# A change to a kernel

A Trainium2 kernel in Tile. Each change is traced through the code before it is run; then its result is given, and at the end why.

## The inputs

From the reference program:

~~~python
D_MODEL = 1024
BATCH = 1
SEQ = 256
DEPTH = 2
GRID_W = 64
CTX_LEN = 256
N_MIXERS = 2
N_ATTN_LAYERS = (DEPTH + N_MIXERS - 1) // N_MIXERS
N_RET_LAYERS = DEPTH // N_MIXERS
HEAD_DIM = 64
N_HEADS = D_MODEL // HEAD_DIM
N_KV_HEADS = N_HEADS // 4
GQA_GROUP = N_HEADS // N_KV_HEADS
WINDOW = 128
ATTN_BLOCK = 128
ATTN_PROJ = (N_HEADS + 2 * N_KV_HEADS) * HEAD_DIM
RET_HEADS = D_MODEL // 256
RET_QK_DIM = D_MODEL // RET_HEADS
RET_V_DIM = 2 * D_MODEL // RET_HEADS
RET_VWIDTH = 2 * D_MODEL
RET_CHUNK = 128
RET_PROJ = 2 * D_MODEL + 2 * RET_VWIDTH
D_FF = -(-8 * D_MODEL // (3 * 256)) * 256
ROPE_BASE = 10000.0
EPS = 1e-6
NEG_INF = -1e30
CHUNK = 64
WIN_CHUNKS = WINDOW // CHUNK
BAND = (WIN_CHUNKS + 1) * CHUNK
ATTN_WIDTH = D_MODEL // 2
N_Q_HEADS = ATTN_WIDTH // HEAD_DIM
N_KV_HEADS_2 = N_Q_HEADS // 4
KV_WIDTH = N_KV_HEADS_2 * HEAD_DIM
LRU_WIDTH = D_MODEL
LRU_BLOCKS = 16
LRU_BLOCK = LRU_WIDTH // LRU_BLOCKS
CONV_WIDTH = 4
LRU_C = 8.0
N_MEM = 256
def setup_inputs(seed=0):
    out = dict(first_inputs(seed))
    for name, value in second_inputs(seed + 1).items():
        if name != "x":
            out[name + "_2"] = value
    return out
def setup_inputs(seed=0):
    import zlib
    import numpy as np
    out = dict(_drawn_inputs(seed))
    spreads = {}
    factors = {'norm1_g': 6.348,
     'norm2_g': 5.336,
     'attn_q_norm': 8.0,
     'attn_k_norm': 8.0,
     'attn_sink': 8.0,
     'ret_gn_g': 8.0,
     'gate_bias_2': 3.754,
     'attn_sinks_2': 200.0,
     'lru_ba_2': 64.0,
     'lru_bx_2': 200.0,
     'mem_norm_2': 8.0,
     'ffn1_norm_2': 8.0,
     'w_attn_out_2': 12.498,
     'conv_w_2': 7.709,
     'conv_b_2': 64.0,
     'lru_wa_2': 8.0,
     'lru_wx_2': 24.435,
     'lru_lambda_2': 8.0,
     'ffn2_norm_2': 8.0,
     'w_lru_out_2': 2.852}
    for name, (base, spread) in spreads.items():
        noise = np.random.default_rng([zlib.crc32(name.encode()), seed]).standard_normal(out[name].shape)
        drawn = base * np.exp(spread * noise) if base else spread * noise
        out[name] = jnp.asarray(drawn.astype(out[name].dtype))
    for name, factor in factors.items():
        out[name] = (out[name] * factor).astype(out[name].dtype)
    return out
~~~

## The kernel

This version passes the check below. Parts that the changes do not touch are left out, as marked.

~~~python
from contextlib import ExitStack
import numpy as np
import concourse.bass as bass
import concourse.tile as tile
from concourse import mybir
F32 = mybir.dt.float32
F32R = mybir.dt.float32r
BF16 = mybir.dt.bfloat16
AF = mybir.ActivationFunctionType
ALU = mybir.AluOpType
AX = mybir.AxisListType
PSUM = bass.MemoryType.PSUM
D = 1024
KC = 8
T = 256
NF = 22
EPS = 1e-6
NEG = -1e30
HP = []
for _c in range(8):
    HP += [_c, _c + 4] if _c < 4 else [_c + 4, _c + 8]
HP2 = []
for _c in range(4):
    HP2 += [_c, _c + 4]
FFN_GROUPS = [2] + [1] * 20
MIX_EARLY_G = 4
LAG = 2
class _Vec:
    def __init__(self):
        self.n = 0
        self.at = {}
    def add(self, name, n):
        self.at[name] = (self.n, n)
        self.n += n
# ... lines 35 to 61 left out
VEC = _vec_table()
def _groups(n, gs):
    out, m = [], 0
    for g in gs:
        out.append(list(range(m, m + g)))
        m += g
    assert m == n, (m, n)
    return out
def _order_proj(nk, groups, m0=0):
    return [(k, m0 + m) for grp in groups for k in range(nk) for m in grp]
def _order_ffn(ms_groups):
    o = []
    for grp in ms_groups:
        for k in range(KC):
            for m in grp:
                o += [(k, m), (k, NF + m)]
    return o
G_QKV_K = [[0, 1]]
G_PAIR8 = [[0, 1], [2, 3], [4, 5], [6, 7]]
G_WO = [[0, 1], [2, 3], [4], [5, 6, 7]]
G_OUT = [[0, 1], [2, 3], [4, 5], [6], [7]]
G_RET_OUT = [[0, 1, 2, 3], [4, 5], [6], [7]]
G_DOWN = [[m] for m in range(8)]
G_DOWN_XC = [[m] for m in range(6)] + [[6, 7]]
G_FFN = _groups(NF, FFN_GROUPS + [1] * (NF - sum(FFN_GROUPS)))
G_FFN_H = [_groups(11, [2] + [1] * 9), [[m + 11 for m in g] for g in _groups(11, [1] * 11)]]
def _tiles(parts):
    sel = []
    for w, order in parts:
        k, m = w.shape
        t = w.reshape(k // 128, 128, m // 128, 128).transpose(0, 2, 1, 3)
        ks = np.array([a for a, _ in order])
        ms = np.array([b for _, b in order])
        sel.append(t[ks, ms])
    s = np.concatenate(sel)
    n = s.shape[0]
    assert n % 16 == 0, n
    return np.ascontiguousarray(s.reshape(n // 16, 16, 128, 128).transpose(0, 2, 1, 3)).reshape(n // 16, 128, 2048)
def _feat(v):
    v = np.asarray(v)
    return v.reshape(-1, 128).T
def _cols_by_heads(w, heads, hd):
    k = w.shape[0]
    return np.ascontiguousarray(w.reshape(k, -1, hd)[:, heads].reshape(k, -1))
def _rope_ang(n, head_dim):
    axis = head_dim // 2
    inv = (np.float32(10000.0) ** (-np.arange(0, axis, 2, dtype=np.float32) / np.float32(axis))).astype(np.float32)
    row = (np.arange(n) // 64).astype(np.float32)
    col = (np.arange(n) % 64).astype(np.float32)
    return row[:, None] * inv, col[:, None] * inv
# ... lines 112 to 146 left out
CONST = _const_tables()
CONST_COMMON = ["ident"]
CONST_A = ["cos0", "sin0", "rot", "sel", "wmask"]
CONST_R = ["cos1", "sin1", "rdist"]
CONST_M = ["alibi"]
def _const_pack(names):
    return np.ascontiguousarray(np.concatenate([CONST[n] for n in names], 1))
def _const_at(names):
    at, o = {}, 0
    for n in names:
        at[n] = (o, CONST[n].shape[1])
        o += CONST[n].shape[1]
    return at, o
# ... lines 160 to 175 left out
def _prepare(inp):
    f = {k: np.asarray(v) for k, v in inp.items()}
    a = {}
    def fm(x):
        return np.ascontiguousarray(x.T.reshape(KC, 128, T).transpose(1, 0, 2)).reshape(128, KC * T)
# ... lines 181 to 193 left out
    wo = f["attn_w_o"][0].reshape(16, 64, D)[HP].reshape(D, D)
    a["wo"] = _tiles([(wo, _order_proj(KC, G_WO))])
# ... lines 196 to 237 left out
    vec = {"c": _feat(f["c"][0]), "c_ctx": _feat(f["c_ctx"]), "final": _feat(f["final_norm_2"]),
           "gn": _feat(f["ret_gn_g"][0])}
    rep = lambda v: np.broadcast_to(np.asarray(v).reshape(1, -1), (128, np.asarray(v).size))
    vec["qgain"] = np.tile(f["attn_q_norm"][0], 2)[:, None]
    vec["kgain"] = np.tile(f["attn_k_norm"][0], 2)[:, None]
# ... lines 243 to 266 left out
class _Kernel:
    def __init__(self, tc, A, out, stop=None):
        self.tc, self.nc, self.A, self.out, self.stop = tc, tc.nc, A, out, stop
    def load(self, dst, src):
        self.nc.sync.dma_start(out=dst, in_=src)
    def load2(self, dst, src):
        self.nc.scalar.dma_start(out=dst, in_=src)
    def split(self, hi, lo, src):
        self.nc.scalar.copy(hi, src)
        self.nc.vector.tensor_tensor(out=lo, in0=src, in1=hi.bitcast(F32), op=ALU.subtract)
    def mm3(self, ps, w, x, start, stop):
        nc = self.nc
        nc.tensor.matmul(ps, lhsT=w[0], rhs=x[0], start=start, stop=False)
        nc.tensor.matmul(ps, lhsT=w[0], rhs=x[1], start=False, stop=False)
        nc.tensor.matmul(ps, lhsT=w[1], rhs=x[0], start=False, stop=stop)
    def v(self, name, i=None, n=1):
        o, w = VEC.at[name]
        if i is None:
            return self.vec[:, o:o + w]
        return self.vec[:, o + i:o + i + n]
    def pool(self, name, **kw):
        return self.tc.tile_pool(name=name, bufs=1, **kw)
    def stream(self, name, first=1):
        return _Stream(self, self.A[name], first)
    def pp(self):
        return self.p_pp.tile([128, 512], F32, name="pp", tag="pp")
    def pa(self):
        return self.p_pa.tile([128, 512], F32, name="pa", tag="pa")
    def rstd_rs(self, acc, inv_n, pool=None):
# ... lines 296 to 302 left out
        ms = self.p_sm.tile([128, 2], F32, name="ms")
        nc.vector.tensor_scalar(out=ms, in0=st[:, 0:4:2], scalar1=inv_n, scalar2=EPS, op0=ALU.mult, op1=ALU.add)
        rs = (pool or self.p_sm).tile([128, 2], F32, name="rs")
        nc.gpsimd.tensor_tensor(out=rs, in0=ms, in1=self.mhalf, op=ALU.pow)
        return rs
    def rstd_ps(self, rs):
        bp = self.pa()
        for t in range(2):
            self.nc.tensor.matmul(bp[:, 128 * t:128 * t + 128], lhsT=rs[:, t:t + 1].to_broadcast([128, 128]),
                                  rhs=self.ident, start=True, stop=True)
        return bp[:, 0:256]
    def rstd_bc(self, rs, pool=None):
        bc = (pool or self.p_sm).tile([128, 256], F32, name="bc", tag="bc")
        self.nc.scalar.copy(bc, self.rstd_ps(rs))
        return bc
    def rstd_steps(self, acc, inv_n, out):
        rs = self.rstd_rs(acc, inv_n)
        yield
        out.append(self.rstd_bc(rs))
        yield
    def sumsq(self, src, pool):
        acc = _Acc(self, pool, "acc", KC)
        for k in range(KC):
            acc.add(src[:, k])
        return acc
    def run(self):
        tc, nc, A = self.tc, self.nc, self.A
        with ExitStack() as es:
            P = lambda name, bufs, **kw: es.enter_context(tc.tile_pool(name=name, bufs=bufs, **kw))
# ... lines 332 to 339 left out
            self.vec = base.tile([128, VEC.n], F32, name="vec")
            self.load(self.vec, A["vec"])
            self.ident = base.tile([128, 128], F32, name="ident")
            self.load(self.ident, A["k_common"])
            self.ones = base.tile([128, 128], F32, name="ones")
            nc.vector.memset(self.ones, 1.0)
            self.mhalf = base.tile([128, 2], F32, name="mhalf")
            nc.vector.memset(self.mhalf, -0.5)
            self.eps = base.tile([128, 1], F32, name="eps")
            nc.vector.memset(self.eps, EPS)
            self.identb = base.tile([128, 128], BF16, name="identb")
            nc.vector.tensor_copy(self.identb, self.ident)
            self.X = base.tile([128, KC, T], F32, name="X")
            self.hh = base.tile([128, KC, 512], F32R, name="hh")
            self.hl = base.tile([128, KC, 512], F32R, name="hl_")
            self.kvd = [self.p_dram.tile([128, 2048], F32, name=f"kvd{l}") for l in range(2)]
            with ExitStack() as e1:
                self.p_b1 = e1.enter_context(tc.tile_pool(name="b1", bufs=1))
# ... lines 358 to 360 left out
    def dump(self, tiles):
        for i, t in enumerate(tiles):
            self.nc.sync.dma_start(out=self.out[:, 2048 * i:2048 * i + 2048], in_=t.rearrange("p k t -> p (k t)"))
    def ada_steps(self, l, groups, pool=None):
        nc = self.nc
        for g in groups:
            ps = self.pp()
            for k in range(KC):
                raw = (self.p_raw.tile([128, 2048], F32, name="raw", tag="raw") if pool is None else
                       pool.tile([128, 2048], F32, name="araw", tag="araw", bufs=3))
                self.load(raw, self.A["ada"][(l * 3 + g) * 8 + k])
                for q in range(4):
                    nc.tensor.matmul(ps[32 * q:32 * q + 32, :], lhsT=self.cact[:, k, :],
                                     rhs=raw[:, 512 * q:512 * q + 512], start=k == 0, stop=k == KC - 1)
                if k < KC - 1:
                    yield
            self.ada_done(l, g, ps, 2)
            yield
    def ada_steps_v(self, l, pool):
        nc = self.nc
        for g in range(3):
            n = 2 if g == 0 else 1
            acc = [pool.tile([128, 2048], F32, name="ada_acc", tag=f"ada_acc{s}") for s in range(n)]
            for k in range(KC):
                raw = self.p_raw.tile([128, 2048], F32, name="raw", tag="raw")
                self.load(raw, self.A["ada"][(l * 3 + g) * 8 + k])
                for s in range(n):
                    c = self.cact[:, k, s:s + 1]
                    if k == 0:
                        nc.scalar.activation(acc[s], raw, AF.Copy, scale=c)
                        continue
                    for h in range(2):
                        o = slice(1024 * h, 1024 * h + 1024)
                        nc.vector.scalar_tensor_tensor(out=acc[s][:, o], in0=raw[:, o], scalar=c, in1=acc[s][:, o],
                                                       op0=ALU.mult, op1=ALU.add)
                if k < KC - 1:
                    yield
            ps = self.pp()
            for s in range(n):
                for q in range(4):
                    nc.tensor.matmul(ps[32 * q:32 * q + 32, :], lhsT=self.units[:, s], rhs=acc[s][:, 512 * q:512 * q + 512],
                                     start=s == 0, stop=s == n - 1)
            self.ada_done(l, g, ps, n)
            yield
    def ada_done(self, l, g, ps, n):
        nc = self.nc
        tr = self.p_b1.tile([128, 512], F32, name="adatr")
        nc.vector.transpose(tr, ps)
        for s in range(n):
            nc.vector.tensor_add(self.ada[l][s][:, 16 * g:16 * g + 16], tr[:, s:512:32],
                                 self.v(f"ada_b{l}", 16 * g, 16))
    def modulated(self, k, hi, lo, src, bc, G, shift):
        nc = self.nc
        u = self.p_sm.tile([128, 256], F32, name="mu", tag="t256", bufs=5)
        if k % 3 == 2:
            nc.vector.tensor_scalar_mul(u, src, G)
        else:
            nc.scalar.activation(u, src, AF.Copy, scale=G)
        t = self.p_sm.tile([128, 256], F32, name="mt", tag="t256", bufs=5)
        nc.vector.tensor_mul(t, u, bc)
        nc.scalar.activation(hi, t, AF.Identity, bias=shift)
        nc.vector.scalar_tensor_tensor(out=lo, in0=t, scalar=shift, in1=hi.bitcast(F32), op0=ALU.add,
                                       op1=ALU.subtract)
    def gained(self, hi, lo, x, g):
        self.nc.scalar.activation(hi, x, AF.Copy, scale=g)
        self.nc.vector.scalar_tensor_tensor(out=lo, in0=x, scalar=g, in1=hi.bitcast(F32), op0=ALU.mult,
                                            op1=ALU.subtract)
    def gain(self, l, s, which, name):
        G = self.p_b1.tile([128, 8], F32, name=f"G{name}")
        self.nc.vector.scalar_tensor_tensor(
            out=G, in0=self.ada[l][s][:, 8 * which:8 * which + 8], scalar=1.0,
            in1=self.v(f"norm{1 if which == 1 else 2}_g{l}"), op0=ALU.add, op1=ALU.mult)
        return G
    def ada_p(self, l, s, which):
        return self.ada[l][s][:, 8 * which:8 * which + 8]
    def norm_mod(self, l, which, s, acc):
        rs = self.rstd_rs(acc, 1.0 / D)
        yield
        bc = self.rstd_ps(rs)
        G, sh = self.gain(l, s, 1 + 3 * which, f"{l}{s}{which}"), self.ada_p(l, s, 3 * which)
        src, o = (self.X, self.C)[s], slice(256 * s, 256 * s + 256)
        for k in range(KC):
            self.modulated(k, self.hh[:, k, o], self.hl[:, k, o], src[:, k], bc, G[:, k:k + 1], sh[:, k:k + 1])
        yield
    def hx(self, k):
        return self.hh[:, k, 0:256], self.hl[:, k, 0:256]
    def hxc(self, k):
        return self.hh[:, k], self.hl[:, k]
    def proj(self, ws, groups, nk, rhs, n, evac, each=None):
        per = 512 // n
        for gi, grp in enumerate(groups):
            nb = (len(grp) + per - 1) // per
            banks = [self.pp() for _ in range(nb)]
            ps = [banks[i // per][:, n * (i % per):n * (i % per) + n] for i in range(len(grp))]
            for k in range(nk):
                x = rhs(k)
                for i in range(len(grp)):
                    first = i % per == 0
                    last = i % per == per - 1 or i == len(grp) - 1
                    self.mm3(ps[i], ws.next(), x, k == 0 and first, k == nk - 1 and last)
                if each is not None:
                    each(gi, k)
            evac(grp, ps, banks)
    def proj_xc(self, ws, grp, nk, rhs, evac):
        tiles = [[ws.next() for _ in grp] for _ in range(nk)]
        for s in range(2):
            banks = [self.pp() for _ in range((len(grp) + 1) // 2)]
            ps = [banks[i // 2][:, 256 * (i % 2):256 * (i % 2) + 256] for i in range(len(grp))]
            for k in range(nk):
                x = tuple(v[:, 256 * s:256 * s + 256] for v in rhs(k))
                for i in range(len(grp)):
                    last = i % 2 == 1 or i == len(grp) - 1
                    self.mm3(ps[i], tiles[k][i], x, k == 0 and i % 2 == 0, k == nk - 1 and last)
            evac(s, grp, ps)
    def block1(self):
        nc, A = self.nc, self.A
        b1 = self.p_b1
        ec = ExitStack()
        self.p_c = ec.enter_context(self.pool("ctx", side="right"))
        self.C = self.p_c.tile([128, KC, T], F32, name="C")
        cact = self.cact = b1.tile([128, KC, 32], F32, name="cact")
        nc.vector.memset(cact, 0.0)
        nc.scalar.activation(cact[:, :, 0:1], self.v("c").unsqueeze(2), AF.Silu)
        nc.scalar.activation(cact[:, :, 1:2], self.v("c_ctx").unsqueeze(2), AF.Silu)
        self.units = b1.tile([128, 2, 32], F32, name="units")
        nc.vector.memset(self.units, 0.0)
        for s in range(2):
            nc.vector.memset(self.units[:, s, s:s + 1], 1.0)
        self.ada = [[b1.tile([128, 48], F32, name=f"ada{l}{s}") for s in range(2)] for l in range(2)]
        with self.pool("start") as pool:
            self.start(pool)
        with self.pool("att") as pool:
            self.attention0(pool)
        if self.stop == "attn":
            self.dump([self.X, self.C])
            return ec.close()
        for _ in self.norm_mod(0, 1, 0, self.acc_x):
            pass
        with self.pool("f0") as pool:
            self.ffn0(pool, self.ada_steps_v(1, pool), self.norm_mod(0, 1, 1, self.acc_c))
        if self.stop == "ffn0":
            self.dump([self.X, self.C])
            return ec.close()
        for _ in self.norm_mod(1, 0, 0, self.acc_x):
            pass
        norm_c = self.norm_mod(1, 0, 1, self.acc_c)
        with self.pool("ret") as pool, ExitStack() as ez:
            self.retention(pool, norm_c, ec, ez)
        if self.stop == "ret":
            return self.dump([self.X])
        for _ in self.norm_mod(1, 1, 0, self.acc_x):
            pass
        g2 = self.ada_p(1, 0, 5)
        ws = self.stream("ffn1")
        with self.pool("f1") as pool:
            self.ffn(pool, ws, None, lambda m: g2[:, m:m + 1], self.v("ffn1_norm0"))
        if self.stop == "ffn1":
            return self.dump([self.X])
    def start(self, pool):
        nc, A = self.nc, self.A
        M = pool.tile([128, KC, T], F32, name="M")
# ... lines 522 to 525 left out
        mhl = [pool.tile([128, KC, T], F32R, name=f"m{n}") for n in "hl"]
        kv = pool.tile([128, 2048], F32, name="kv")
        mk = [self.memkv(pool, M, *mhl, kv, l) for l in range(2)]
        for _ in range(2):
# ... lines 530 to 532 left out
        xn = pool.tile([128, KC, 512], F32, name="xn")
# ... lines 534 to 541 left out
        for _ in range(3):
            next(ada0)
            next(mk[1])
        for _ in ada0:
            pass
        G = [self.gain(0, s, 1, f"0{s}0") for s in range(2)]
        for _ in mk[1]:
            pass
        for k in range(KC):
            for s in range(2):
# ... lines 552 to 555 left out
                t = self.p_sm.tile([128, 256], F32, name="mt", tag="t256", bufs=5)
                nc.vector.tensor_scalar(out=t, in0=x, scalar1=g, scalar2=sh, op0=ALU.mult, op1=ALU.add)
                nc.vector.tensor_tensor(out=lo, in0=t, in1=hi.bitcast(F32), op=ALU.subtract)
    def memkv(self, pool, M, mh, ml, kv, l):
# ... lines 560 to 562 left out
        if l == 0:
            acc = self.sumsq(M, pool)
        ws = self.stream(f"memkv_{l}", 2 if l == 0 else 1)
        def norm(gi, k):
            if l == 0 and k == 4:
                self.rs_mem = self.rstd_rs(acc, 1.0 / D, pool)
            if l == 0 and k == 6:
                self.bc_mem = self.rstd_bc(self.rs_mem, pool)
        def ev(grp, ps, banks):
            o = 256 * grp[0]
            nc.vector.tensor_mul(kv[:, o:o + 512].rearrange("p (a q) -> p a q", a=2),
                                 banks[0].rearrange("p (a q) -> p a q", a=2),
                                 self.bc_mem.unsqueeze(1).to_broadcast([128, 2, 256]))
        for grp in ([0, 1], [2, 3]):
            self.proj(ws, [grp], KC, lambda k: (mh[:, k], ml[:, k]), 256, ev, norm if grp[0] == 0 else None)
            yield
        banks = [self.pp(), self.pp()]
# ... lines 580 to 592 left out
    def softmax_den(self, pool, nb, sums, sink, shape):
        nc = self.nc
        n = int(np.prod(shape))
        if sink is not None:
            v = lambda t: t.rearrange("p (a b) -> p a b", a=shape[0])
            e = pool.tile([128, n], F32, name="es", tag="es", bufs=2)
            nc.vector.tensor_tensor(out=v(e), in0=v(nb), in1=sink.unsqueeze(2).to_broadcast([128] + shape), op=ALU.add)
            nc.scalar.activation(e, e, AF.Exp)
            nc.vector.tensor_add(sums, sums, e)
        ri = pool.tile([128, n], F32, name="ri", tag="ri", bufs=2)
        nc.vector.reciprocal(ri, sums)
        return ri
    def attention0(self, pool):
        nc, A = self.nc, self.A
        at, nw = _const_at(CONST_A)
        ct = pool.tile([128, nw], F32, name="ctA")
        self.load2(ct, A["k_a"])
        cs = lambda n: ct[:, at[n][0]:at[n][0] + at[n][1]]
        maskb = pool.tile([128, 256], BF16, name="maskb")
        nc.vector.tensor_copy(maskb, cs("wmask"))
        nsink = pool.tile([128, 16], F32, name="nsink")
        nc.vector.tensor_scalar_mul(nsink, self.v("sink"), -1.0)
        ws = self.stream("qkv")
        kf = pool.tile([128, 2, 512], F32, name="kf", tag="PTx0")
        ks = pool.tile([128, 2, 2, 512], F32R, name="ks")
        kl = pool.tile([128, 2, 512], F32R, name="kl")
        halves = (slice(0, 64), slice(64, 128))
        qf = pool.tile([128, KC, 512], F32, name="qf")
        V = pool.tile([128, 4, 256], F32, name="V")
        ada = self.ada_steps(0, [1])
        ada_each = lambda gi, k: next(ada, None) if k % 4 == 2 else None
        def gained(ps, dst, gain):
            nc.scalar.activation(dst, ps, AF.Copy, scale=gain)
            sq = pool.tile([128, 512], F32, name="sq5", tag="sq5", bufs=2)
            nc.scalar.activation(sq, ps, AF.Square)
            return sq
        def rope(dst, src):
            rp = self.pa()
            nc.tensor.matmul(rp[:, 0:256], lhsT=cs("rot"), rhs=src, start=True, stop=True)
            t = pool.tile([128, 256], F32, name="rt", tag="rt", bufs=2)
            nc.vector.tensor_mul(t, rp[:, 0:256], cs("sin0"))
            nc.gpsimd.tensor_mul(dst, src, cs("cos0"))
            nc.gpsimd.tensor_add(dst, dst, t)
        def squares(stat, sq, c, last):
            for t in range(4):
                nc.tensor.matmul(stat[32 * t:32 * t + 32, 0:128], lhsT=cs("sel")[:, 32 * c:32 * c + 32],
                                 rhs=sq[:, 128 * t:128 * t + 128], start=c == 0, stop=c == last)
        def rstd(stat, n, name):
            stt = pool.tile([128, 128], F32, name="stt", tag="stt", bufs=1)
            nc.scalar.copy(stt, stat[:, 0:128])
            tp = self.pa()
            nc.tensor.transpose(tp[:, 0:128], stt, self.ident)
            rr = pool.tile([128, 4 * n], F32, name="rr", tag="rr", bufs=1)
            nc.scalar.activation(rr.rearrange("p (r t) -> p r t", t=4),
                                 tp[:, 0:128].rearrange("p (t r) -> p r t", t=4)[:, 0:n], AF.Sqrt, scale=1.0 / 64,
                                 bias=self.eps)
            rs = pool.tile([128, 4 * n], F32, name=name)
            nc.vector.reciprocal(rs, rr)
            return rs
        def ev_k(grp, ps, banks):
            stat = self.pa()
            gs = []
            for i, c in enumerate(grp):
                g = pool.tile([128, 512], F32, name="kg", tag="kg", bufs=2)
# ... lines 657 to 659 left out
            for i, c in enumerate(grp):
                g = gs[i]
                r = pool.tile([128, 256], F32, name="kr", tag="kr", bufs=2)
# ... lines 663 to 672 left out
                for j in range(2):
                    for h in range(2):
                        nc.scalar.copy(ks[halves[h], c, j], kf[halves[j], c])
                    nc.vector.tensor_tensor(out=kl[halves[j], c], in0=kf[halves[j], c],
                                            in1=ks[halves[j], c, j].bitcast(F32), op=ALU.subtract)
        self.proj(ws, G_QKV_K, KC, self.hxc, 512, ev_k, ada_each)
        stat = self.pa()
        def ev_q(grp, ps, banks):
            for i, c in enumerate(grp):
                g = pool.tile([128, 256], F32, name="qg", tag="kr", bufs=2)
                sq = pool.tile([128, 512], F32, name="sq5", tag="sq5", bufs=2)
                nc.scalar.activation(sq, ps[i], AF.Square)
                nc.scalar.activation(g, ps[i][:, 0:256], AF.Copy, scale=self.v("qgain"))
                nc.scalar.activation(qf[:, c, 256:512], ps[i][:, 256:512], AF.Copy, scale=self.v("qgain"))
                squares(stat, sq, c, KC - 1)
                rope(qf[:, c, 0:256], g)
        self.proj(ws, G_PAIR8, KC, self.hxc, 512, ev_q, ada_each)
        for _ in ada:
            pass
        rq = rstd(stat, 16, "rsq")
        rs8 = pool.tile([128, 16, 4], F32, name="rs8")
        nc.vector.tensor_scalar_mul(rs8.rearrange("p r t -> p (r t)"), rq, 0.125)
        rsn = pool.tile([128, 16, 4], F32, name="rsn")
        nc.vector.tensor_scalar_mul(rsn.rearrange("p r t -> p (r t)"), rq, -0.125)
        pair, live = {}, {}
        nk = (512, 512, 256)
        def head(c, u):
            kc = c // 4
            if u == 0:
                qs = [pool.tile([128, 512], F32R, name=f"qs{j}", tag=("sq5", "kg")[j], bufs=2) for j in range(2)]
# ... lines 703 to 706 left out
                nb, sums = (pool.tile([128, 2, 4], F32, name=n, tag=n, bufs=3) for n in ("nb", "sums"))
                pair[c] = dict(q=qs, nb=nb, sums=sums)
            qs = pair[c]["q"]
            banks = [self.pa(), self.pa()]
            n = nk[u]
            ts = (u,) if u < 2 else (2, 3)
            for i, t in enumerate(ts):
                q = slice(128 * t, 128 * t + 128)
# ... lines 715 to 725 left out
            p = pool.tile([128, 2, 512], F32, name="p", tag="p", bufs=3)
            mx = pool.tile([128, 2, w], F32, name="mx", tag="mx", bufs=4)
# ... lines 728 to 740 left out
        def tail(c, u):
            p = live.pop((c, u))
            for j in range(2):
                if u == 0:
                    pair[c]["x", j] = pool.tile([128, 4, 256], F32, name="PTx", tag=f"PTx{j}", bufs=1)
                if u == 2:
                    pair[c]["c", j] = pool.tile([128, 2, 256], F32, name="PTc", tag=f"PTc{j}", bufs=1)
                pt = self.pp()
                for i in range(4):
                    o = 128 * i if u < 2 else 256 * (i % 2) + 128 * (i // 2)
                    nc.tensor.transpose(pt[:, o:o + 128], p[:, j, 128 * i:128 * i + 128], self.ident)
                if u < 2:
                    dst, src = pair[c]["x", j][:, :, 128 * u:128 * u + 128], pt.rearrange("p (a q) -> p a q", q=128)
                else:
                    dst, src = pair[c]["c", j].rearrange("p a q -> p (a q)"), pt
                if j == 0:
                    nc.vector.tensor_copy(dst, src)
                else:
                    nc.scalar.copy(dst, src)
        def finish(c):
            pr = pair.pop(c)
            kc = c // 4
            f = lambda t: t.rearrange("p j t -> p (j t)")
            ri = self.softmax_den(pool, f(pr["nb"]), f(pr["sums"]), self.v("sink", 2 * c, 2), [2, 4])
            po, bp = self.pp(), self.pp()
# ... lines 766 to 781 left out
            o = pool.tile([128, 512], F32, name="of", tag="of", bufs=2)
# ... lines 783 to 785 left out
        def values():
            banks = [self.pp(), self.pp()]
            for k in range(KC):
                wh, wl = ws.next(2)
                for t in range(4):
                    ps = banks[t // 2][:, 256 * (t % 2):256 * (t % 2) + 256]
                    s = slice(128 * t, 128 * t + 128)
                    nc.tensor.matmul(ps, lhsT=self.hh[:, k, s], rhs=wh, start=k == 0 and t % 2 == 0, stop=False)
                    nc.tensor.matmul(ps, lhsT=self.hh[:, k, s], rhs=wl, start=False, stop=False)
                    nc.tensor.matmul(ps, lhsT=self.hl[:, k, s], rhs=wh, start=False, stop=k == KC - 1 and t % 2 == 1)
            for b in range(2):
                nc.scalar.copy(V[:, 2 * b:2 * b + 2].rearrange("p a d -> p (a d)"), banks[b])
# ... lines 798 to 807 left out
        g = [self.ada_p(0, s, 2) for s in range(2)]
        ada = self.ada_steps(0, [2])
        self.out_xc(self.stream("wo"), G_WO, KC, self.hxc, g, lambda gi, k: next(ada, None) if k % 3 == 2 else None)
        for _ in ada:
            pass
    def resid2(self, g, squares=True):
        def one(s, m, ps):
            dst, acc = ((self.X, self.acc_x), (self.C, self.acc_c))[s]
            self.nc.vector.scalar_tensor_tensor(out=dst[:, m], in0=ps, scalar=g[s][:, m:m + 1], in1=dst[:, m],
                                                op0=ALU.mult, op1=ALU.add)
            if squares:
                acc.add(dst[:, m])
        def ev(grp, ps, banks):
            for i, m in enumerate(grp):
                for s in range(2):
                    one(s, m, ps[i][:, 256 * s:256 * s + 256])
        def ev_xc(s, grp, ps):
            for i, m in enumerate(grp):
                one(s, m, ps[i])
        return ev, ev_xc
    def out_xc(self, ws, groups, nk, rhs, g, each=None):
        self.acc_x = _Acc(self, self.p_sm, "accx")
        self.acc_c = _Acc(self, self.p_c, "accc")
        ev, ev_xc = self.resid2(g)
        self.proj(ws, groups[:-1], nk, rhs, 512, ev, each)
        self.proj_xc(ws, groups[-1], nk, rhs, ev_xc)
    def ffn0(self, pool, ada1, norm_c):
        nc = self.nc
        ws = self.stream("ffn0")
        g = [self.ada_p(0, s, 5) for s in range(2)]
        for half in range(2):
            th = pool.tile([128, 11, 512], F32R, name="th", tag="th")
            tl = pool.tile([128, 11, 512], F32R, name="tl", tag="tl")
            for grp in G_FFN_H[half]:
                if len(grp) == 2:
                    tiles = [[ws.next() for _ in range(4)] for _ in range(KC)]
                    for s in range(2):
                        banks = [self.pp() for _ in grp]
                        for k in range(KC):
                            x = tuple(v[:, 256 * s:256 * s + 256] for v in self.hxc(k))
                            for i in range(4):
                                self.mm3(banks[i // 2][:, 256 * (i % 2):256 * (i % 2) + 256], tiles[k][i], x,
                                         k == 0 and i % 2 == 0, k == KC - 1 and i % 2 == 1)
                            if s == 0 and k in (2, 4):
                                next(norm_c)
                        for i, m in enumerate(grp):
                            m -= 11 * half
                            f = pool.tile([128, 256], F32, name="fs", tag="fs", bufs=2)
                            nc.scalar.activation(f, banks[i][:, 0:256], AF.Silu)
                            h = pool.tile([128, 256], F32, name="fh", tag="fh", bufs=2)
                            nc.vector.tensor_mul(h, f, banks[i][:, 256:512])
                            o = slice(256 * s, 256 * s + 256)
                            self.split(th[:, m, o], tl[:, m, o], h)
                    continue
                banks = [[self.pp(), self.pp()] for _ in grp]
                for k in range(KC):
                    x = self.hxc(k)
                    for i in range(len(grp)):
                        for u in range(2):
                            self.mm3(banks[i][u], ws.next(), x, k == 0, k == KC - 1)
                    if k == 2:
                        next(ada1, None)
                for i, m in enumerate(grp):
                    m -= 11 * half
                    s = pool.tile([128, 512], F32, name="fs", tag="fs", bufs=2)
                    nc.scalar.activation(s, banks[i][0], AF.Silu)
                    h = pool.tile([128, 512], F32, name="fh", tag="fh", bufs=2)
                    nc.vector.tensor_mul(h, s, banks[i][1])
                    self.split(th[:, m], tl[:, m], h)
            rhs = lambda k: (th[:, k], tl[:, k])
            if half == 0:
                self.proj(ws, G_DOWN, 11, rhs, 512, self.resid2(g, False)[0],
                          lambda gi, k: next(ada1, None) if k == 4 else None)
            else:
                self.out_xc(ws, G_DOWN_XC, 11, rhs, g)
        for _ in ada1:
            pass
    def ffn(self, pool, ws, acc, scal, next_g):
        nc = self.nc
        th = pool.tile([128, NF, 256], F32R, name="th", tag="th")
        tl = pool.tile([128, NF, 256], F32R, name="tl", tag="tl")
        norm, bc = None, []
        if acc is not None:
            norm = self.rstd_steps(acc, 1.0 / D, bc)
        for grp in G_FFN:
            banks = [self.pp() for _ in grp]
            for k in range(KC):
                x = self.hx(k)
                for i in range(len(grp)):
                    for u in range(2):
                        self.mm3(banks[i][:, 256 * u:256 * u + 256], ws.next(), x, k == 0 and u == 0,
                                 k == KC - 1 and u == 1)
                if norm is not None and grp is G_FFN[0] and k in (2, 4):
                    next(norm)
            for i, m in enumerate(grp):
                src = banks[i]
                if norm is not None:
                    src = pool.tile([128, 512], F32, name="fn", tag="fn", bufs=2)
                    nc.vector.tensor_mul(src.rearrange("p (a q) -> p a q", a=2), banks[i].rearrange("p (a q) -> p a q", a=2),
                                         bc[0].unsqueeze(1).to_broadcast([128, 2, 256]))
                s = pool.tile([128, 256], F32, name="fs", tag="fs", bufs=2)
                nc.scalar.activation(s, src[:, 0:256], AF.Silu)
                h = pool.tile([128, 256], F32, name="fh", tag="fh", bufs=2)
                nc.vector.tensor_mul(h, s, src[:, 256:512])
                self.split(th[:, m], tl[:, m], h)
        self.acc_x = _Acc(self, self.p_sm, "accx")
        self.proj(ws, G_DOWN, NF, lambda k: (th[:, k], tl[:, k]), 256, self.resid1(scal, next_g))
    def resid1(self, scal, next_g):
        nc = self.nc
        def ev(grp, ps, banks):
            for i, m in enumerate(grp):
                x = self.X[:, m]
                nc.vector.scalar_tensor_tensor(out=x, in0=ps[i], scalar=scal(m), in1=x, op0=ALU.mult, op1=ALU.add)
                if next_g is not None:
                    self.gained(*self.hx(m), x, next_g[:, m:m + 1])
                self.acc_x.add(x)
        return ev
    def log1p(self, pool, e, w, name):
        nc = self.nc
        t = [pool.tile([128, w], F32, name=f"{name}{i}") for i in range(4)]
# ... lines 928 to 938 left out
    def exp_neg_abs(self, pool, x, w, name):
        nc = self.nc
        a = pool.tile([128, w], F32, name=name)
        nc.scalar.activation(a, x, AF.Abs)
        nc.scalar.activation(a, a, AF.Exp, scale=-1.0)
        return a
    def retention(self, pool, norm_c, ec, ez):
        nc, A = self.nc, self.A
        at, nw = _const_at(CONST_R)
        ct = pool.tile([128, nw], F32, name="ctR")
        self.load2(ct, A["k_r"])
        cs = lambda n: ct[:, at[n][0]:at[n][0] + at[n][1]]
        cos2 = cs("cos1").unsqueeze(1).to_broadcast([128, 2, 256])
        sin2 = cs("sin1").unsqueeze(1).to_broadcast([128, 2, 256])
        B = cs("rdist")
        lg = pool.tile([128, 8], F32, name="lg")
        l1 = self.log1p(pool, self.exp_neg_abs(pool, self.v("decay"), 8, "dea"), 8, "dl")
        nc.vector.scalar_tensor_tensor(out=lg, in0=self.v("decay"), scalar=0.0, in1=l1, op0=ALU.min, op1=ALU.subtract)
        lgn = pool.tile([128, 8], F32, name="lgn")
        nc.vector.tensor_scalar_mul(lgn, lg, -1.0)
        lg256 = pool.tile([128, 8], F32, name="lg256")
        nc.vector.tensor_scalar_mul(lg256, lg, 256.0)
        ws = self.stream("ret")
        tmp = lambda w: pool.tile([128, w], F32, name="tmp", tag=f"tmp{w}", bufs=3 if w == 512 else 2)
        hd = [{} for _ in range(4)]
        def decay(h):
            Dm = hd[h]["D"] = pool.tile([128, 4, 256], F32, name="Dm", tag="Dm", bufs=1)
# ... lines 966 to 977 left out
        def queries(h, each):
            qh, ql = hd[h]["q"] = [pool.tile([128, 512], F32R, name="q" + n, tag="q" + n) for n in "hl"]
            def ev(grp, ps, banks):
                b = banks[0].rearrange("p (a q) -> p a q", a=2)
                t1, t2 = tmp(512), tmp(512)
                nc.vector.tensor_mul(t1.rearrange("p (a q) -> p a q", a=2), b, cos2)
                nc.vector.tensor_mul(t2.rearrange("p (a q) -> p a q", a=2), b, sin2)
                nc.vector.tensor_sub(t1[:, 0:256], t1[:, 0:256], t2[:, 256:512])
                nc.vector.tensor_add(t1[:, 256:512], t1[:, 256:512], t2[:, 0:256])
                self.split(qh, ql, t1)
            self.proj(ws, [[0, 1]], KC, self.hx, 256, ev, each)
        def keys(h, each):
            kh, kl = hd[h]["k"] = [pool.tile([128, 2, 512], F32R, name="k" + n, tag="k" + n) for n in "hl"]
            def ev(grp, ps, banks):
                t1, t2 = tmp(512), tmp(512)
                for i in range(2):
                    s = slice(256 * i, 256 * i + 256)
                    nc.vector.tensor_mul(t1[:, s], ps[i][:, 0:256], cs("cos1"))
                    nc.vector.tensor_mul(t2[:, s], ps[i][:, 0:256], cs("sin1"))
                    self.split(kh[:, i, 256:512], kl[:, i, 256:512], ps[i][:, 256:512])
                nc.vector.tensor_sub(t1[:, 0:256], t1[:, 0:256], t2[:, 256:512])
                nc.vector.tensor_add(t1[:, 256:512], t1[:, 256:512], t2[:, 0:256])
                for i in range(2):
                    s = slice(256 * i, 256 * i + 256)
                    self.split(kh[:, i, 0:256], kl[:, i, 0:256], t1[:, s])
            self.proj(ws, [[0, 1]], KC, self.hxc, 512, ev, each)
        def values(h):
            hd[h]["v"] = []
            for half in range(2):
                vh, vl = (pool.tile([128, 4, 256], F32R, name="v" + n, tag="v" + n, bufs=2) for n in "hl")
# ... lines 1008 to 1018 left out
                for b in range(2):
                    f = lambda v: v[:, 2 * b:2 * b + 2].rearrange("p a d -> p (a d)")
                    self.split(f(vh), f(vl), banks[b])
        def scores(h):
            (qh, ql), (kh, kl) = hd[h]["q"], hd[h]["k"]
            Ph, Pl = hd[h]["P"] = [pool.tile([128, 4, 256], F32R, name="P" + n, tag="P" + n) for n in "hl"]
            Df = hd[h]["D"].rearrange("p a q -> p (a q)")
            for kp in range(2):
# ... lines 1027 to 1035 left out
                nc.vector.scalar_tensor_tensor(out=p, in0=ps, scalar=1.0 / 16, in1=Df[:, 512 * kp:512 * kp + 512],
                                               op0=ALU.mult, op1=ALU.mult)
                f = lambda v: v[:, 2 * kp:2 * kp + 2].rearrange("p a q -> p (a q)")
                self.split(f(Ph), f(Pl), p)
        def gates(h):
            sg = hd[h]["g"] = pool.tile([128, 4, 256], F32, name="sg", tag="sg")
            def ev(grp, ps, banks):
                nc.scalar.activation(sg[:, grp[0]:grp[0] + 2].rearrange("p a q -> p (a q)"), banks[0], AF.Silu)
            self.proj(ws, [[0, 1], [2, 3]], KC, self.hx, 256, ev)
        def outputs(h):
            Ph, Pl = hd[h]["P"]
            O = pool.tile([128, 4, 256], F32, name="O", tag="O")
# ... lines 1048 to 1079 left out
        for h in range(4):
            if h == 0:
                decay(0)
                queries(0, lambda gi, k: next(norm_c) if k in (1, 3) else None)
                ec.close()
                pz = ez.enter_context(self.pool("retz", side="right"))
                zh, zl = (pz.tile([128, 16, 256], F32R, name="z" + n) for n in "hl")
                keys(0, None)
            else:
                queries(h, None)
                o = outputs(h - 1)
                next(o)
                decay(h)
                keys(h, lambda gi, k: next(o) if k in (2, 5, 7) else None)
            values(h)
            scores(h)
# ... lines 1096 to 1098 left out
        g1 = self.ada_p(1, 0, 2)
        self.acc_x = _Acc(self, self.p_sm, "accx")
        self.proj(self.stream("reto"), G_RET_OUT, 16, lambda k: (zh[:, k], zl[:, k]), 256,
                  self.resid1(lambda m: g1[:, m:m + 1], None), lambda gi, k: next(o) if gi == 0 and k in (2, 5, 7) else None)
    def block2(self):
        nc = self.nc
# ... lines 1105 to 1123 left out
    def mix(self, pool, l, acc):
        nc, A = self.nc, self.A
        tmp = lambda w, nm, bufs=1: pool.tile([128, w], F32, name=nm, tag=nm, bufs=bufs)
        com, es = pool, ExitStack()
        pool = es.enter_context(self.pool(f"mixe{l}"))
        al = pool.tile([128, 384], F32, name="al", tag="xc")
        self.load2(al, A["k_m"])
        alb = pool.tile([128, 384], BF16, name="alb")
        nc.vector.tensor_copy(alb, al)
        slopes = pool.tile([128, 8, 128], BF16, name="slopes")
# ... lines 1134 to 1138 left out
        for nm in ("lru_wa", "lru_wx"):
            w = pool.tile([128, 8, 128], F32, name=nm)
# ... lines 1141 to 1145 left out
        mk = pool.tile([128, 4, 256], F32, name="mk", tag="la")
        mv = pool.tile([128, 2, 512], F32, name="mv", tag="mul")
# ... lines 1148 to 1155 left out
        for nm, n in (("gate_bias", 24), ("lru_ba", 8), ("lru_bx", 8)):
            half[nm] = com.tile([128, n], F32, name="h" + nm)
            nc.vector.tensor_scalar_mul(half[nm], self.v(f"{nm}{l}"), 0.5)
        ws = self.stream(f"mix_{l}")
        kf = tmp(256, "kf")
        qf = pool.tile([128, 4, 256], F32, name="qf")
        vT = pool.tile([128, 256], F32, name="vT", tag="PT", bufs=3)
        V = pool.tile([128, 2, 128], F32, name="V")
        cq = pool.tile([128, 4, 256], F32, name="cq")
        Oa = [com.tile([128, 4, 256], F32R, name=f"Oa{i}") for i in range(2)]
        Om = [com.tile([128, 4, 256], F32R, name=f"Om{i}") for i in range(2)]
        gy = pool.tile([128, 8, 256], F32, name="gy")
        lru = (self.hh[:, :, 256:512], self.hl[:, :, 256:512])
        bcs = []
        norm = self.rstd_steps(acc, 1.0 / D, bcs)
        def scaled(dsts):
            def ev(grp, ps, banks):
                for i, m in enumerate(grp):
                    nc.vector.tensor_mul(dsts[m], ps[i], bcs[0])
            return ev
# ... lines 1176 to 1179 left out
        def exps(p, banks, nb, sums, scale, nsink):
            mx = pool.tile([128, len(banks)], F32, name="mx", tag="mx", bufs=4)
            for i, b in enumerate(banks):
                nc.vector.reduce_max(out=mx[:, i:i + 1], in_=b, axis=AX.X)
            if nsink is None:
                nc.vector.tensor_scalar(out=nb, in0=mx, scalar1=-scale, scalar2=None, op0=ALU.mult)
            else:
                nc.vector.scalar_tensor_tensor(out=nb, in0=mx, scalar=-scale, in1=nsink, op0=ALU.mult, op1=ALU.min)
            for i, b in enumerate(banks):
                nc.scalar.activation(p[i], b, AF.Exp, scale=scale, bias=nb[:, i:i + 1], accum_out=sums[:, i:i + 1])
        def stats(n):
            return [pool.tile([128, n], F32, name=nm, tag=nm, bufs=4) for nm in ("nb", "sums")]
        def normal(dst, po, ri, w):
            bp = self.pa()
            for t in range(2):
                for j in range(128 // w):
                    i = t * (128 // w) + j
                    nc.tensor.matmul(bp[w * j:w * j + w, 128 * t:128 * t + 128],
                                     lhsT=ri[:, i:i + 1].to_broadcast([128, w]), rhs=self.ident,
                                     start=t == 0, stop=t == 1)
            o = pool.tile([128, 256], F32, name="of", tag="of", bufs=2)
            nc.scalar.copy(o, bp[:, 0:256])
            nc.vector.tensor_mul(o, po, o)
            self.split(*dst, o)
        def mem_job(h):
# ... lines 1205 to 1208 left out
            p = pool.tile([128, 2, 256], F32, name="p", tag="p", bufs=2)
# ... lines 1210 to 1217 left out
            PM = pool.tile([128, 2, 256], F32, name="PM", tag="PT", bufs=3)
# ... lines 1219 to 1226 left out
        def win_job(c):
            cols = (slice(0, 128), slice(128, 384))
            nb, sums = stats(4)
            p = pool.tile([128, 2, 384], F32, name="p", tag="p", bufs=2)
# ... lines 1231 to 1245 left out
            PT = []
            for j in range(2):
# ... lines 1248 to 1251 left out
                PT.append(pool.tile([128, 512], F32, name="PT", tag="PT", bufs=3))
                nc.scalar.copy(PT[j][:, 0:384], pt[:, 0:384])
            yield
            e = pool.tile([128, 4], F32, name="es", tag="es", bufs=2)
# ... lines 1256 to 1260 left out
            ri = pool.tile([128, 4], F32, name="ri", tag="ri", bufs=2)
# ... lines 1262 to 1273 left out
        def advance(*new):
            for g in new:
                next(g)
            running[:] = [g for g in running if next(g, self) is not self] + list(new)
# ... lines 1278 to 1291 left out
        def ev_yr(grp, ps, banks):
            for i, m in enumerate(grp):
                m -= 10
                y, u = (pool.tile([128, 256], F32, name=n, tag=n, bufs=2) for n in ("y", "yu"))
                nc.vector.tensor_mul(y, ps[i], bcs[0])
                nc.scalar.activation(u, y, AF.Square)
                nc.vector.tensor_scalar(out=u, in0=u, scalar1=0.044715, scalar2=1.0, op0=ALU.mult, op1=ALU.add)
                nc.vector.tensor_mul(u, u, y)
                nc.scalar.activation(u, u, AF.Tanh, scale=float(np.sqrt(2.0 / np.pi)))
                nc.vector.scalar_tensor_tensor(out=gy[:, m], in0=u, scalar=1.0, in1=y, op0=ALU.add, op1=ALU.mult)
# ... lines 1302 to 1306 left out
        def ev_xr(grp, ps, banks):
            for i, m in enumerate(grp):
                m -= 18
                xp = pool.tile([128, 259], F32, name="xp", tag="xp", bufs=2)
                nc.vector.memset(xp[:, 0:3], 0.0)
                nc.vector.tensor_mul(xp[:, 3:259], ps[i], bcs[0])
                if m % 4 == 0:
                    xcs[m // 4] = pool.tile([128, 4, 256], F32, name="xc", tag="xc")
# ... lines 1315 to 1319 left out
        def lru_group(q):
            xc = xcs[q]
            a = pool.tile([128, 4, 256], F32, name="la", tag="la")
            ti = pool.tile([128, 4, 256], F32, name="ti", tag="ti")
            mu = pool.tile([128, 4, 256], F32, name="mul", tag="mul")
# ... lines 1325 to 1349 left out
        def gates(m):
            for b in range(3):
                bank = self.pp()
                for k in range(KC):
                    self.mm3(bank[:, 0:256], ws.next(), self.hx(k), k == 0, k == KC - 1)
                g = com.tile([128, 256], F32, name="g", tag="g", bufs=3 * MIX_EARLY_G + 2)
                nc.vector.tensor_mul(g, bank[:, 0:256], bcs[0])
                nc.scalar.activation(g, g, AF.Tanh, scale=0.5, bias=half["gate_bias"][:, 8 * b + m:8 * b + m + 1])
                gt[b, m] = g
# ... lines 1359 to 1368 left out
        mgh = pool.tile([128, 8, 256], F32R, name="mgh")
        mgl = pool.tile([128, 8, 256], F32R, name="mgl")
# ... lines 1371 to 1386 left out
        self.acc_x = _Acc(self, self.p_sm, "accx")
# ... lines 1388 to 1390 left out
class _Acc:
    def __init__(self, kern, pool, name, n=KC):
        self.k, self.n, self.i = kern, n, 0
        self.parts = [pool.tile([128, 256], F32, name=name, tag=name, bufs=1)]
    def add(self, x):
        nc = self.k.nc
        if self.i == 0:
            nc.scalar.activation(self.parts[0], x, AF.Square)
        else:
            sq = self.k.p_sm.tile([128, 256], F32, name="sq", tag="t256", bufs=5)
            nc.scalar.activation(sq, x, AF.Square)
            nc.vector.tensor_add(self.parts[0], self.parts[0], sq)
        self.i += 1
class _Stream:
    def __init__(self, kern, ap, first):
        self.k, self.ap, self.i, self.first = kern, ap, 0, first
    def next(self, n=1):
        k = self.k
        b, j = divmod(self.i, 8)
        assert j + n <= 8
        if j == 0:
            if b % 2 == 0:
                self.raw = k.p_raw.tile([128, 2048], F32, name="raw", tag="raw")
                pieces = self.first if b == 0 else 1
                for i in range(pieces):
                    c = slice(2048 * i // pieces, 2048 * (i + 1) // pieces)
                    k.load(self.raw[:, c], self.ap[b // 2][:, c])
            self.hi = k.p_hl.tile([128, 1024], F32R, name="whi", tag="whi")
            self.lo = k.p_hl.tile([128, 1024], F32R, name="wlo", tag="wlo")
            o = 1024 * (b % 2)
            k.split(self.hi, self.lo, self.raw[:, o:o + 1024])
        self.i += n
        s = slice(128 * j, 128 * j + 128 * n)
        return self.hi[:, s], self.lo[:, s]
def build(tc, names, aps, out, stop=None):
    _Kernel(tc, dict(zip(names, aps)), out, stop).run()
def kernel(**inputs):
# ... lines 1428 to 1431 left out
    aps = [nc.dram_tensor(f"in_{n}", x.shape, mybir.dt.from_np(x.dtype), kind="ExternalInput").ap()
           for n, x in a.items()]
    out = nc.dram_tensor("out_0", (128, 2048), F32, kind="ExternalOutput").ap()
# ... lines 1435 to 1440 left out
~~~

## The check

Each version is built for the chip and then run in the instruction-level simulator with its race detector on. The run must end, and the outputs must be finite and agree with the reference within bounds. A version can fail by a data race, a semaphore race, a deadlock, NaN or inf, wrong values, a read of memory that it has not written, or a refusal by the build. The simulator fills memory that was never written with NaN and refuses most reads of bytes that still belong to an earlier tile. Tile gives a tile its slot at its first write; tiles of one tag take their slots in the order in which the code first writes them, while other ready work may be reordered; a deadlock over slots is found when the kernel is built.

## Change 1, to the kernel above

~~~diff
--- before.py
+++ after.py
@@ -461,7 +461,7 @@
                 if each is not None:
                     each(gi, k)
             evac(grp, ps, banks)
-    def proj_xc(self, ws, grp, nk, rhs, evac):
+    def proj_xc(self, ws, grp, nk, rhs, evac, each):
         tiles = [[ws.next() for _ in grp] for _ in range(nk)]
         for s in range(2):
             banks = [self.pp() for _ in range((len(grp) + 1) // 2)]
@@ -471,6 +471,8 @@
                 for i in range(len(grp)):
                     last = i % 2 == 1 or i == len(grp) - 1
                     self.mm3(ps[i], tiles[k][i], x, k == 0 and i % 2 == 0, k == nk - 1 and last)
+                if s == 1:
+                    each(k)
             evac(s, grp, ps)
     def block1(self):
         nc, A = self.nc, self.A
@@ -494,15 +496,11 @@
         if self.stop == "attn":
             self.dump([self.X, self.C])
             return ec.close()
-        for _ in self.norm_mod(0, 1, 0, self.acc_x):
-            pass
         with self.pool("f0") as pool:
             self.ffn0(pool, self.ada_steps_v(1, pool), self.norm_mod(0, 1, 1, self.acc_c))
         if self.stop == "ffn0":
             self.dump([self.X, self.C])
             return ec.close()
-        for _ in self.norm_mod(1, 0, 0, self.acc_x):
-            pass
         norm_c = self.norm_mod(1, 0, 1, self.acc_c)
         with self.pool("ret") as pool, ExitStack() as ez:
             self.retention(pool, norm_c, ec, ez)
@@ -807,7 +805,8 @@
                 tail(*units[i - LAG])
         g = [self.ada_p(0, s, 2) for s in range(2)]
         ada = self.ada_steps(0, [2])
-        self.out_xc(self.stream("wo"), G_WO, KC, self.hxc, g, lambda gi, k: next(ada, None) if k % 3 == 2 else None)
+        self.out_xc(self.stream("wo"), G_WO, KC, self.hxc, g, (0, 1),
+                    lambda gi, k: next(ada, None) if k in (2, 4, 6) else None)
         for _ in ada:
             pass
     def resid2(self, g, squares=True):
@@ -825,12 +824,13 @@
             for i, m in enumerate(grp):
                 one(s, m, ps[i])
         return ev, ev_xc
-    def out_xc(self, ws, groups, nk, rhs, g, each=None):
+    def out_xc(self, ws, groups, nk, rhs, g, norm, each=None):
         self.acc_x = _Acc(self, self.p_sm, "accx")
         self.acc_c = _Acc(self, self.p_c, "accc")
         ev, ev_xc = self.resid2(g)
         self.proj(ws, groups[:-1], nk, rhs, 512, ev, each)
-        self.proj_xc(ws, groups[-1], nk, rhs, ev_xc)
+        norm = self.norm_mod(*norm, 0, self.acc_x)
+        self.proj_xc(ws, groups[-1], nk, rhs, ev_xc, lambda k: next(norm) if k in (nk // 3, nk * 2 // 3) else None)
     def ffn0(self, pool, ada1, norm_c):
         nc = self.nc
         ws = self.stream("ffn0")
@@ -879,7 +879,7 @@
                 self.proj(ws, G_DOWN, 11, rhs, 512, self.resid2(g, False)[0],
                           lambda gi, k: next(ada1, None) if k == 4 else None)
             else:
-                self.out_xc(ws, G_DOWN_XC, 11, rhs, g)
+                self.out_xc(ws, G_DOWN_XC, 11, rhs, g, (1, 0))
         for _ in ada1:
             pass
     def ffn(self, pool, ws, acc, scal, next_g):
~~~

### Trace

1. The diff, hunk by hunk.
 - `proj_xc` gains a required parameter `each`, and with `s == 1` it calls `each(k)` after the matmuls of step k.
 - `block1` loses the two loops that drain `norm_mod(0, 1, 0, self.acc_x)` and `norm_mod(1, 0, 0, self.acc_x)`.
 - `attention0` passes `(0, 1)` to `out_xc`. It steps `ada` at `k in (2, 4, 6)` instead of `k % 3 == 2`.
 - `out_xc` gains `norm`, builds `self.norm_mod(*norm, 0, self.acc_x)` and steps it at `nk // 3` and `nk * 2 // 3`.
 - `ffn0` passes `(1, 0)`.
 - Buffers concerned: `hh` and `hl` columns 0:256, `X`, `accx`, `ada[l][0]`, tags `t256`, `raw`, `pa`, `pp`, and the `G…` tiles.

2. Arguments. `def norm_mod(self, l, which, s, acc)` receives (0, 1, 0, acc) from attention and (1, 0, 0, acc) from `ffn0`. These equal the removed calls. The `G` names stay "G001" and "G100", so pool `b1` gains no tile. `self.acc_x` is taken as an argument after `out_xc` has set the new `_Acc`, so the generator holds the right object. `out_xc` has two callers in the printed code, both updated, and `proj_xc` has one. `block2` is partly left out; no `C` tile belongs to the later printed stages, and no other caller can be seen.

3. Number of steps. `norm_mod` yields twice: after `rstd_rs`, and after the loop of `modulated`. The lambda uses a bare `next(norm)`. With nk = 8 the steps are k = 2 and 5; with nk = 11 they are k = 3 and 7. That is two calls, only for s = 1. Both reach a yield, so no StopIteration arises, and all eight `modulated` calls are emitted. Nothing follows the second yield, so leaving the generator unfinished drops no instruction.

4. Is `acc_x` complete at the first step? For `wo`, `G_WO[:-1]` covers m = 0..4. `ev` runs `one(0, m, …)`, which adds X for those five. The xc group is [5, 6, 7]; `evac(0, grp, ps)` adds three more before the s = 1 pass begins. That makes 8 adds. For `ffn0`, `G_DOWN_XC[:-1]` covers 0..5 and the last group [6, 7], again 8. The half-0 projection uses `resid2(g, False)` and adds nothing to an accumulator; its updates of X come earlier in the code. The s = 1 evacuation alters only `self.C` and `acc_c`. Hence X and `acc_x` are final when the norm reads them.

5. Are the modulation vectors written before the attention norm's second step? `which = 1` needs `gain(l, s, 4)`, columns 32:40, and shift `ada_p(0, 0, 3)`, columns 24:32. Column 24 lies in group 1 (16:32), drained by `for _ in ada: pass` before the heads. Columns 32:40 lie in group 2, from `ada_steps(0, [2])`. That generator yields after k = 0..6, and its eighth call runs k = 7 and `ada_done`. The old schedule gave 2 calls for each of 3 groups, six, with the rest drained after `out_xc`. That would have left group 2 unwritten here. The new schedule gives 3 calls for each of the three groups [0, 1], [2, 3], [4], nine in all. The eighth falls at gi = 2, k = 4, and the ninth returns None. `ada_done` is therefore emitted before `proj_xc`, and Tile sees a write followed by a read. One call fewer in each group would have failed; nine suffices.

6. There is a related read in the same stage: gates `g` are columns 16:24 of group 1, written as before. The context norm of `ffn0` uses `ada[0][1]`, written in the same `ada_done` with n = 2.

7. The vectors for the `ffn0` norm: (1, 0) needs columns 0:8 and 8:16 of `ada[1][0]`, both group 0 of `ada_steps_v`. Eight calls finish a group. In half 0, nine single groups call once at k = 2, which finishes group 0 at the eighth. `G_DOWN` adds eight calls and half 1 eleven, 28 against 24. Everything is emitted before `out_xc`.

8. Does the norm overwrite operands still wanted? In attention the rhs of `wo` is `self.hxc`, the same `hh` and `hl` that the norm overwrites. The pass s = 0 reads columns 0:256 for k = 0..7 and is wholly emitted before any step of the norm. The remaining s = 1 matmuls, k = 6 and 7 after the second step, use `v[:, 256 * s:256 * s + 256]`, columns 256:512. The norm writes `o = slice(0, 256)`. Bytes are disjoint, and the write after read against the s = 0 matmuls and the earlier groups is recorded by Tile. If the tracker took the ranges more coarsely, the later matmuls would merely wait for the norm, which depends on none of them. In `ffn0` the rhs is `th`/`tl`; the gate matmuls that read `hh` are all earlier.

9. Could the added PE work close a cycle? In the s = 1 stream, the norm's statistics and `rstd_ps` matmuls stand between mm3 calls. (`rstd_rs` is partly left out; its use of `acc` is unchanged.) PE waits there for DVE and ACT to finish the s = 0 evacuation, which needs only s = 0 banks already accumulated. Pool's `pow` needs `ms`. None of these needs a later PE instruction. All weight tiles were taken up front by `tiles = [[ws.next() …`, so no weight split lies between.

10. PSUM. The norm's bank comes from `self.pa()`, while the s = 1 banks come from `self.pp()`. An open accumulation in a pp bank is therefore not cleared by `start=True` in the pa bank; the Trainium skill's PSUM page confines that clearing to one bank and the written quadrants. `bp` lives until the eighth `modulated`. The next pa users are the context norm in `ffn0`, or `queries` in retention, after it. The `ada` pp bank is now freed before `proj_xc`, earlier than before.

11. Slots. `t256` has 5 buffers; each `modulated` takes two, used by ACT and DVE at once, and the s = 1 `sq` tiles come after these. In `t256` only `u` is held across a later allocation that it needs, the one for `t`. `accx` has one buffer: the first `_Acc` is read by the attention norm before `ffn0` writes the second. Extra `raw` tiles from denser `ada` calls are each consumed by matmuls already next on PE. In group [4] the stream's raw tile waits for its second half while two ada tiles pass. The old calls at k = 2 and 5 in that group did likewise, so the number held together does not grow. The pool's depth is in an unseen line of `run`.

12. Consumers. `ffn0` reads `hh[:, :, 0:256]` in its first group's s = 0 pass and gets the norm's result. Its `norm_c` fills 256:512 before the s = 1 pass. In retention, `queries(0)` uses `self.hx`, columns 0:256, written by the moved norm. The context half follows at steps 1 and 3, before `keys`.

13. Operands of the moved instructions are unchanged: `tensor_mul(t, u, bc)` has one PSUM input, and Pool touches only SBUF tiles `ms`, `mhalf`, `rs`.

14. Weighing: no fault was found. The riskiest access is the overwrite of `hh[:, k, 0:256]` while `wo` still runs. It is closed by `x = tuple(v[:, 256 * s:256 * s + 256] for v in rhs(k))` with s = 1. The modulation reads are closed by the nine ada calls. The forecast is that the version passes.

Verdict before the run: it passes the check (chance of passing: 93 in 100).

### Result

The version passed the check.

## Why change 1 passed

A near version read memory that it had not written, or went out of bounds:

~~~text
RuntimeError: Attempt to read data for sbuf tensor ada00_107 (id: 18) accessed memory that's uninitialized
~~~

From that version to this one:

~~~diff
--- before.py
+++ after.py
@@ -807,5 +807,5 @@
         ada = self.ada_steps(0, [2])
         self.out_xc(self.stream("wo"), G_WO, KC, self.hxc, g, (0, 1),
-                    lambda gi, k: next(ada, None) if k % 3 == 2 else None)
+                    lambda gi, k: next(ada, None) if k in (2, 4, 6) else None)
         for _ in ada:
             pass
~~~

The delicate point is the order of two emissions. `out_xc` now runs `norm_mod(0, 1, 0, …)` inside `proj_xc`. Its second step, at k = 5 of the s = 1 pass, calls `self.gain(l, s, 1 + 3 * which, …)`, which reads columns 32:40 of `ada[0][0]`. Those columns are written only by `ada_done` for group 2, on the eighth call of `ada_steps(0, [2])`. Until `out_xc` returns, that generator is stepped only in `self.proj(ws, groups[:-1], …)`, over the three groups `[0, 1], [2, 3], [4]`.

The line `if k in (2, 4, 6)` gives nine calls. The eighth falls in group `[4]` at k = 4, so the write is emitted before `proj_xc` begins.

The near version differs only in that line. `k % 3 == 2` gives k = 2 and 5, six calls, and the drain `for _ in ada` comes after `out_xc`. `gain` would then read columns 32:40 before any write. The message names `ada00_107`, the tile `f"ada{l}{s}"` with l = 0 and s = 0. It names no instruction; the `gain` read is the likely one.

The deciding rule comes from the stated check and the message: a VectorE read of SBUF bytes not yet written is refused. Tile's ordering cannot help when the write is emitted after the read.

On a chip. No chip run of this version is shown, and a pass in the simulator leaves that open.

The trace in hindsight. The forecast was right. Step 5 decided it: six calls before, nine now, `ada_done` on the eighth at gi = 2, k = 4. It also predicted that the old schedule "would have left group 2 unwritten here", which the near version's message bears out.

Recounted: norm steps at k = 2 and 5, or 3 and 7; eight adds to `acc_x` in each stage; 9 + 8 + 11 = 28 calls against 24; two ada loads in group `[4]`.

Steps 9, 10 and 11 leaned on `rstd_rs` and the pool depths in `run`, which are left out. The pass settles that the slots suffice at build and that the overwrite of `hh[:, k, 0:256]` is ordered in the simulator.

To carry over. When a generator that reads a table is moved into an earlier loop, count the calls that drive the table's own generator and check that its last write is emitted before the moved read.
